# A change to a kernel

A Trainium2 kernel in raw Bass. Each change is traced through the code before it is run; then its result is given, and at the end why.

## The inputs

From the reference program:

~~~python
D_MODEL = 1024
BATCH = 1
SEQ = 256
DEPTH = 2
DEC_BATCH = 8
DEC_SEQ = 4
PAST_LEN = 1024
PAGE_SIZE = 128
N_EVEN = (DEPTH + 1) // 2
N_ODD = DEPTH // 2
EPS = 1e-6
D_A = D_MODEL // 2
CONV_A_WIDTH = 31
GDN_HEADS = 4
GDN_DK = 128
GDN_DV = 128
GDN_CONV = 4
GDN_CHUNK = 64
QKV_W = GDN_HEADS * (2 * GDN_DK + GDN_DV)
IN_AB = 2 * D_A + QKV_W + GDN_HEADS * GDN_DV + 2 * GDN_HEADS
C_PATTERNS = ((128, 1), (512, 4), (2048, 16))
N_GROUPS = len(C_PATTERNS)
C_HEADS = 8
C_HD = D_MODEL // C_HEADS
ROT_DIM = C_HD // 4
ROPE_THETA = 500000.0
ATT_BLOCK = 128
IN_C = 3 * N_GROUPS * C_HEADS * C_HD
PEER_HEADS = 8
N_KEYS = 128
N_EXPERTS = N_KEYS * N_KEYS
PEER_TOPK = 16
PEER_DKEY = 128
PEER_HALF = PEER_DKEY // 2
PEER_BLOCK = 128
PLE_DIM = 256
kernel_name = 'hybrid_conv_delta_dilated_peer_decode_step'
~~~

The reference program's inputs, by name, type and shape:

~~~text
x_prompt: float32 [1, 256, 1024]
x_sample: float32 [8, 4, 1024]
state_conv_a: float32 [1, 8, 30, 512]
state_conv_qkv: float32 [1, 8, 3, 1536]
state_delta: float32 [1, 8, 4, 128, 128]
cache_kv_w128: float32 [1, 8, 128, 2, 8, 128]
cache_kv_w512: float32 [1, 8, 512, 2, 8, 128]
cache_kv_w2048: float32 [1, 8, 1024, 2, 8, 128]
p_prompt: float32 [2, 1, 256, 256]
p_sample: float32 [2, 8, 4, 256]
norm_mix: float32 [2, 1024]
norm_ffn: float32 [2, 1024]
norm_ple: float32 [2, 1024]
norm_final: float32 [1024]
w_in_ab: float32 [1, 1024, 3080]
conv_a_w: float32 [1, 31, 512]
conv_a_b: float32 [1, 512]
ln_a_g: float32 [1, 512]
ln_a_b: float32 [1, 512]
conv_qkv_w: float32 [1, 4, 1536]
a_log: float32 [1, 4]
dt_bias: float32 [1, 4]
gdn_norm_g: float32 [1, 128]
w_out_ab: float32 [1, 1024, 1024]
w_in_c: float32 [1, 1024, 9216]
w_out_c: float32 [1, 1024, 1024]
peer_wq: float32 [2, 1024, 1024]
peer_keys: float32 [2, 8, 2, 128, 64]
peer_u: float32 [2, 16384, 1024]
peer_v: float32 [2, 16384, 1024]
ple_gate: float32 [2, 1024, 1024]
ple_proj: float32 [2, 256, 1024]
~~~

## The kernel

This version passes the check below. Parts that the changes do not touch are left out, as marked.

~~~python
from contextlib import ExitStack
import numpy as np
import concourse.bass as bass
from concourse import mybir
F32 = mybir.dt.float32
U32 = mybir.dt.uint32
ALU = mybir.AluOpType
ACT = mybir.ActivationFunctionType
AX_X = mybir.AxisListType.X
D = 1024
KC = D // 128
SEQ, DEC_B, DEC_T = 256, 8, 4
PAST = 1024
NS = DEC_B * DEC_T
NTOK = SEQ + NS
# ... lines 16 to 25 left out
PATTERNS = ((128, 1), (512, 4), (2048, 16))
NG, CH, HD = 3, 8, 128
# ... lines 28 to 30 left out
PH, NKEY, TOPK = 8, 128, 16
SLOTS = PH * TOPK
PLE = 256
ATT_SCALE = HD ** -0.5
class Chain:
    def __init__(self, eng, sem):
        self.eng, self.sem, self.n = eng, sem, 0
    def step(self, ins):
        self.n += 1
        ins.then_inc(self.sem, 1)
    def settle(self, lag=0):
        if self.n - lag > 0:
            self.eng.wait_ge(self.sem, self.n - lag)
    def __call__(self, ins):
        self.step(ins)
        self.settle()
class Phase:
# ... lines 48 to 55 left out
    def sb(self, name, shape, dt=F32):
        return self.ctx.enter_context(self.nc.sbuf_tensor(f"{self.name}_{name}", shape, dt))
    def ps(self, name, shape):
        return self.ctx.enter_context(self.nc.psum_tensor(f"{self.name}_{name}", shape, F32))
    def sem(self, name):
        self.sems.append(self.nc.alloc_semaphore(f"{self.name}_{name}"))
        return self.sems[-1]
def broadcast_rows(dram_row, n, parts=128):
    return bass.AP(tensor=dram_row.tensor, offset=dram_row.offset, ap=[[0, parts], [1, n]])
def over(ap, axis, n):
    pat = [list(p) for p in ap.ap]
    pat.insert(axis, [0, n])
    return bass.AP(tensor=ap.tensor, offset=ap.offset, ap=pat)
def shape_constants():
# ... lines 70 to 72 left out
    tok = np.concatenate([np.arange(SEQ), PAST + np.tile(np.arange(DEC_T), DEC_B), np.zeros(96)])
    inv = 1.0 / (np.float32(THETA) ** (np.arange(0, ROT, 2, dtype=np.float32) / np.float32(ROT)))
    ang = (tok.astype(np.float32)[:, None] * inv.astype(np.float32)[None, :]).astype(np.float32)
    cos, sin = np.cos(ang.astype(np.float64)), np.sin(ang.astype(np.float64))
    cc = np.concatenate([cos, cos, -sin, sin], 1)
    c["rope"] = cc.reshape(3, 128, 64).transpose(1, 0, 2).reshape(128, 192)
    c["four"] = np.tile(np.eye(32), (4, 1))
    c["iota"] = np.tile(np.arange(16.0), (128, 1))
    g = []
    for size in (CHUNK, DEC_T):
        same = i[:, None] // size == i[None, :] // size
        g += [same & (i[:, None] <= i[None, :]), same, same & (i[:, None] > i[None, :])]
    for lev in range(6):
        s = 1 << lev
        g.append((i[:, None] // (2 * s) == i[None, :] // (2 * s))
                 & (i[:, None] % (2 * s) >= s) & (i[None, :] % (2 * s) < s))
    c["gdn"] = np.stack([m.astype(float) for m in g], 1).reshape(128, -1)
    c["owner"] = np.repeat((i[:32, None] // DEC_T == np.arange(DEC_B)[None]).astype(float), 1, 1)
    c["owner"] = np.tile(c["owner"], (4, 1))
    m = np.full((128, 2, NG, SEQ), NEG)
    for it in range(2):
        rel = (it * 128 + i)[:, None] - np.arange(SEQ)[None]
        for gi, (win, dil) in enumerate(PATTERNS):
            m[:, it, gi][(rel >= 0) & (rel % dil == 0) & (rel // dil <= win // dil)] = 0
    c["band"] = m.reshape(128, -1)
    s = np.full((128, 2, 7 * 128 + 3 * NS), NEG)
    for p in range(128):
        b4, t = p // 32, p % DEC_T
# ... lines 101 to 112 stand in the diff
    with ExitStack() as ctx:
        P = Phase(nc, ctx, name)
        gain_b, sq, st = P.sb("gain", [128, D]), P.sb("sq", [128, 3, D]), P.sb("st", [128, 3, 3])
        pt = [P.ps(f"pt{t}", [128, KC * 128]) for t in range(3)] if hT is not None else None
        gain_in, mean_ready, root_ready, rows_ready, cols_ready, stored, steps = (
            P.sem(s) for s in ("gain_in", "mean_ready", "root_ready", "rows_ready", "cols_ready", "stored",
                               "dve_steps"))
        hT_done = P.sem("hT_done")
        with nc.Block() as block:
            @block.sync
            def _(sp):
                sp.dma_start(gain_b[:], broadcast_rows(gain, D)).then_inc(gain_in, 16)
                if out is not None:
                    for t, (o, p) in enumerate(TILES):
                        sp.wait_ge(rows_ready, t + 1)
                        sp.dma_start(out[t], h[0:p, t, :]).then_inc(stored, 16)
                    sp.wait_ge(stored, 48)
            @block.scalar
            def _(act):
                act.wait_ge(mean_ready, 1)
                nc.scalar.activation(st[:, :, 1], st[:, :, 0], ACT.Sqrt).then_inc(root_ready, 1)
                if hT is not None:
                    for t, (o, p) in enumerate(TILES):
                        act.wait_ge(cols_ready, t + 1)
                        nc.scalar.activation(
                            hT[:, :, o:o + p], pt[t][:, 0:KC * 128].rearrange("q (k c) -> q k c", k=KC)[:, :, 0:p],
                            ACT.Copy).then_inc(hT_done, 1)
            @block.vector
            def _(dve):
# ... lines 142 to 148 left out
                nc.vector.tensor_scalar(st[:, :, 0], st[:, :, 0], 1.0 / D, EPS, ALU.mult, ALU.add).then_inc(
# ... lines 150 to 157 left out
            if hT is not None:
                @block.tensor
                def _(pe):
                    for t, (o, p) in enumerate(TILES):
                        pe.wait_ge(rows_ready, t + 1)
                        for k in range(KC):
                            last = nc.tensor.transpose(pt[t][:, k * 128:k * 128 + p],
                                                       h[0:p, t, k * 128:(k + 1) * 128], K["ident"][0:p, 0:p])
                        last.then_inc(cols_ready, 1)
BANKS = 6
def linear_phase(nc, name, K, xT, w, kc, width, rows, consume, on="vector", ring=3, extra_sb=None,
# ... lines 169 to 171 left out
    with ExitStack() as ctx:
        P = Phase(nc, ctx, name)
# ... lines 174 to 176 left out
        w_in = [P.sem(f"w_in{r}") for r in range(ring)]
        product_ready, bank_free, steps = P.sem("product_ready"), P.sem("bank_free"), P.sem("steps")
# ... lines 179 to 183 left out
        with nc.Block() as block:
            @block.sync
            def _(sp):
                for c, (c0, n) in enumerate(chunks):
                    if c >= ring:
                        sp.wait_ge(product_ready, done_by[c - ring])
                    sp.dma_start(wt[:, c % ring, :, 0:n], wv[:, :, c0:c0 + n]).then_inc(w_in[c % ring], 16)
# ... lines 191 to 217 left out
def add_rows_phase(nc, name, K, xT, w):
    x = K["x"]
    def consume(eng, c, part, acc, ch, ex):
        o, p = TILES[part]
        cols = x[0:p, part, c * 512:(c + 1) * 512]
# ... lines 223 to 227 left out
    linear_phase(nc, name, K, xT, w, KC, width, False, consume, on="scalar")
def conv_phase(nc, name, K, T, zT, mixT, conv, cache_out):
    with ExitStack() as ctx:
        P = Phase(nc, ctx, name)
# ... lines 232 to 243 left out
        p_hist, p_w = P.ps("p_hist", [128, 1024]), P.ps("p_w", [128, 512])
# ... lines 245 to 247 left out
        dve_steps, tail_ready, tail_copied, stored = (
            P.sem(s) for s in ("dve_steps", "tail_ready", "tail_copied", "stored"))
# ... lines 250 to 252 left out
        mark = {}
        with nc.Block() as block:
            @block.vector
            def _(dve):
# ... lines 257 to 284 left out
                def conv_taps(taps, tiles, pad, smp, wt, acc, bias):
                    for k in range(taps):
                        for c in range(tiles):
                            for part in range(2):
                                if k:
                                    ch.settle(lag=2 * tiles - 1)
                                if part == 0:
                                    src, dst = pad[:, c, k:k + SEQ], acc[:, c, 0:SEQ]
                                else:
                                    src = smp[:, c, :, k:k + DEC_T]
                                    dst = acc[:, c, SEQ:].rearrange("p (b t) -> p b t", b=DEC_B)
# ... lines 296 to 337 left out
            def _(sp):
                st = T["state_conv_a"][0].rearrange("b r c -> (b r) c")
# ... lines 340 to 359 left out
            def _(pe):
# ... lines 361 to 383 left out
                for n in range(4):
                    pe.wait_ge(dve_steps, mark["sum", n])
                    pe.wait_ge(tail_copied, 4)
                    src = ca if n == 0 else tmp
                    for c in range(4):
                        dst = p_sum[:, 0:NTOK] if n < 2 else p_sum[:, c * 512:c * 512 + NTOK]
# ... lines 390 to 393 left out
            def _(act):
                nc.scalar.activation(zT[:, 4:8, :], zT[:, 4:8, :], ACT.Sigmoid).then_inc(sig_ready, 1)
                for r in range(4):
                    act.wait_ge(tail_ready, r + 1)
                    src = p_sum[0:62 if r == 0 else 35, r * 512:(r + 1) * 512]
                    dst = tail_a[:] if r == 0 else tail_q[:, (r - 1) * 512:r * 512]
# ... lines 400 to 405 left out
                for c in range(4):
                    nc.scalar.activation(mixT[:, c, :], ca[:, c, :], ACT.Silu, scale=wa[:, c, 32:33],
                                         bias=wa[:, c, 33:34]).then_inc(silu_ready, 1)
# ... lines 409 to 412 left out
def delta_phase(nc, name, K, T, hT, zT, conv, mixT, cache_out):
# ... lines 414 to 435 left out
    with ExitStack() as ctx:
        P = Phase(nc, ctx, name)
# ... lines 438 to 453 left out
        S, vn, vs = P.sb("S", [128, 4, 128]), P.sb("v_new", [128, 4, 128]), P.sb("v_new_s", [NS, 4, 128])
# ... lines 455 to 458 left out
        bank = [P.ps(f"bank{i}", [128, 512]) for i in range(8)]
        loaded, dve_steps, act_steps, stored = (P.sem(s) for s in ("loaded", "dve_steps", "act_steps", "stored"))
        turn = {"gates": P.sem("gate_turn"), "main": P.sem("main_turn")}
        turn.update({t: P.sem(f"tile{t}_turn") for t in range(3)})
        heads = [b[:].rearrange("q (h c) -> q h c", h=4) for b in bank]
        ident = K["ident"]
# ... lines 465 to 480 left out
        with nc.Block() as block:
# ... lines 482 to 621 left out
            def _(dve):
                ch = Chain(dve, dve_steps)
                V = nc.vector
                TT, TS, STT = V.tensor_tensor, V.tensor_scalar, V.scalar_tensor_tensor
# ... lines 626 to 748 left out
        P = Phase(nc, ctx, name)
        rows = P.sb("rows", [128, 2 * PH, 64])
# ... lines 751 to 754 left out
            def _(sp):
                sp.dma_start(rows[:], keys.rearrange("h c m k -> m (h c) k")).then_inc(loaded, 16)
            @block.tensor
            def _(pe):
                pe.wait_ge(loaded, 16)
                for h in range(PH):
                    last = nc.tensor.transpose(pt[:, h * 128:(h + 1) * 128], rows[:, 2 * h:2 * h + 2, :],
                                               K["ident"][:])
                last.then_inc(ready, 1)
            @block.scalar
            def _(act):
                act.wait_ge(ready, 1)
                nc.scalar.activation(keysT[:], pt[:].rearrange("p (h m) -> p h m", h=PH), ACT.Copy).then_inc(copied, 1)
# ... lines 768 to 778 left out
    before = {l: sum(halves[:i]) for i, l in enumerate(loops)}
# ... lines 780 to 785 left out
        P = Phase(nc, ctx, name)
        NH2 = 2 * PH
        iota = P.sb("iota", [128, 16])
        sc = P.sb("scores", [128, NH2, NKEY])
# ... lines 790 to 800 left out
        dots, weights = P.sb("dots", [128, 3, SLOTS]), P.sb("weights", [128, 3, SLOTS])
# ... lines 802 to 804 left out
        ps = [P.ps("scores_p", [128, NH2 * NKEY]), P.ps("scores_s", [128, 1024])]
# ... lines 806 to 808 left out
        consts_in, dve_steps, score_ready, exp_ready, gelu_ready, idx_copied, issued = (
            P.sem(n) for n in ("consts_in", "dve_steps", "score_ready", "exp_ready", "gelu_ready", "idx_copied",
                               "issued"))
# ... lines 812 to 817 left out
        mark = {}
# ... lines 819 to 943 left out
                def exps(g):
                    act.wait_ge(dve_steps, mark["exp", g])
                    A(be[:, g, 0:heads[g]], be[:, g, 0:heads[g]], ACT.Exp).then_inc(exp_ready, 1)
# ... lines 947 to 970 left out
                def scores(g):
                    o, p = TILES[g]
                    for n in range(2 * PH):
                        r = slice(n % 2 * 64, n % 2 * 64 + 64)
                        q, m = (slice(0, 128), n) if g < 2 else (slice(n // 4 * 32, n // 4 * 32 + 32), n % 4)
                        last = nc.tensor.matmul(score(g, m)[q, :], qT[r, n // 2, o:o + p], keysT[r, n // 2, :],
                                                start=True, stop=True)
                    last.then_inc(score_ready, 1)
# ... lines 979 to 1012 left out
            def _(sp):
                sp.dma_start(iota[:], T["c_iota"]).then_inc(consts_in, 16)
                sp.dma_start(four[:], T["c_four"]).then_inc(consts_in, 16)
                for q in range(4):
                    sp.dma_start(h_s[32 * q:32 * q + 32, :], h[0:NS, 2, :]).then_inc(consts_in, 16)
# ... lines 1018 to 1034 left out
def ple_phase(nc, name, K, T, layer):
    x, hT = K["x"], K["hT"]
    with ExitStack() as ctx:
        P = Phase(nc, ctx, name)
        pr, pT = P.sb("p_rows", [128, 3, PLE]), P.sb("pT", [128, 2, NTOK])
# ... lines 1040 to 1044 left out
        pt_ready, pT_ready, acc_ready, gate_ready, acc_free, dve_steps = (
# ... lines 1046 to 1049 left out
            def _(sp):
                sp.dma_start(pr[:, 0:2, :], T["p_prompt"][layer, 0].rearrange("(t p) d -> p t d", p=128)).then_inc(p_in, 16)
                sp.dma_start(pr[0:NS, 2, :], T["p_sample"][layer].rearrange("b t d -> (b t) d")).then_inc(p_in, 16)
                sp.dma_start(wp[:], T["ple_proj"][layer].rearrange("(k p) n -> p k n", p=128)).then_inc(wp_in, 16)
                for c in range(2):
                    sp.dma_start(wg[:, c, :, :], T["ple_gate"][layer].rearrange("(k p) n -> p k n", p=128)
                                 [:, :, c * 512:(c + 1) * 512]).then_inc(wg_in[c], 16)
# ... lines 1057 to 1094 left out
            def _(dve):
                ch = Chain(dve, dve_steps)
                for n, (c, t) in enumerate(jobs):
                    p = TILES[t][1]
                    dve.wait_ge(gate_ready, n + 1)
                    ch(nc.vector.tensor_tensor(sg[0:p, n % 2, :], sg[0:p, n % 2, :], acc[n % 2][0:p, 1, :], ALU.mult))
                    xs = x[0:p, t, c * 512:(c + 1) * 512]
                    nc.vector.tensor_tensor(xs, xs, sg[0:p, n % 2, :], ALU.add).then_inc(acc_free, 1)
def tail(nc, K, T, layer, phases=99, stop=99):
    h, hT = K["h"], K["hT"]
    norm_phase(nc, f"nf{layer}", K, T["norm_ffn"][layer:layer + 1, :], h, hT)
    with ExitStack() as ctx:
        P = Phase(nc, ctx, f"peer{layer}")
# ... lines 1108 to 1114 left out
def qkv_phase(nc, name, K, T, qP, kP, vP, qS, kS, vS, cache_out):
    hT = K["hT"]
# ... lines 1117 to 1123 left out
    with ExitStack() as ctx:
        P = Phase(nc, ctx, name)
        wt = P.sb("w", [128, WR, KC, 512])
        rope = P.sb("rope", [128, 3, 2, ROT])
        rows = P.sb("rows", [128, 4, 4, HD])
# ... lines 1129 to 1132 left out
        rope_in, product_ready, copied, dve_steps, roped, turned_ready, turned_out, stored = (
# ... lines 1134 to 1136 left out
        with nc.Block() as block:
            @block.sync
            def _(sp):
                sp.dma_start(rope[:], T["c_rope"].rearrange("p (t a r) -> p t a r", t=3, a=2)).then_inc(rope_in, 16)
                for c in range(chunks):
                    if c >= WR:
                        sp.wait_ge(product_ready, 3 * (c - WR + 1))
                    sp.dma_start(wt[:, c % WR, :, :], w[:, :, c * 512:(c + 1) * 512]).then_inc(w_in[c % WR], 16)
            @block.gpsimd
            def _(pool):
                n_out = 0
                for n, (c, t) in enumerate(jobs):
                    kind, gi, half = c // 6, c % 6 // 2, c % 2
# ... lines 1150 to 1152 left out
                    if kind == 1:
                        pool.wait_ge(roped, turned.index(n) + 1)
                        src = rows[0:p, turned.index(n) % 4, :, :]
                    else:
                        pool.wait_ge(copied, n + 1)
                        src = (vP[:, t] if t < 2 else vS[:])[:, gi, half * 4:half * 4 + 4, :]
# ... lines 1159 to 1175 left out
            def _(pe):
                def turn(m):
                    n = turned[m]
                    o, p = TILES[jobs[n][1]]
                    pe.wait_ge(roped, m + 1)
                    if m >= 4:
                        pe.wait_ge(turned_out, m - 3)
                    for h in range(4):
                        last = nc.tensor.transpose(pt[m % 4][:, h * 128:h * 128 + p], rows[0:p, m % 4, h, :],
                                                   K["ident"][0:p, 0:p])
                    last.then_inc(turned_ready, 1)
# ... lines 1187 to 1201 left out
            def _(act):
                for n, (c, t) in enumerate(jobs):
# ... lines 1204 to 1207 left out
                    gi, half = c % 6 // 2, c % 2
                    if c < 12:
# ... lines 1210 to 1213 left out
                        dst = rows[0:p, n % 4, :, :]
                    else:
                        dst = (vP[:, t] if t < 2 else vS[:])[:, gi, half * 4:half * 4 + 4, :]
# ... lines 1217 to 1230 left out
            def _(dve):
# ... lines 1232 to 1235 left out
                for m, n in enumerate(turned):
# ... lines 1237 to 1244 left out
                    V.tensor_tensor(rows[0:p, m % 4, :, 0:ROT], a, b, ALU.add).then_inc(roped, 1)
def prompt_attention_phase(nc, name, K, T, qT, kT, v, mixT):
    units = [(h, it) for it in range(2) for h in range(CH)]
    with ExitStack() as ctx:
        P = Phase(nc, ctx, name)
        band = P.sb("band", [128, 2, NG, SEQ])
        s, pT = P.sb("s", [128, 2, NG, SEQ]), P.sb("pT", [128, 2, NG * 2, 128])
        st = P.sb("stats", [128, 2, 4])
        ps = [P.ps(f"scores{b}", [128, 1024]) for b in range(2)]
        pp = P.ps("turned", [128, 1024])
        po = [P.ps(f"out{b}", [128, 512]) for b in range(2)]
        band_in, score_ready, dve_steps, max_ready, exp_ready, norm_ready, turned, copied, out_ready, out_done = (
            P.sem(x) for x in ("band_in", "score_ready", "dve_steps", "max_ready", "exp_ready", "norm_ready",
                               "turned", "copied", "out_ready", "out_done"))
        with nc.Block() as block:
            @block.sync
            def _(sp):
                sp.dma_start(band[:], T["c_band"].rearrange("p (t g n) -> p t g n", t=2, g=NG)).then_inc(band_in, 16)
            @block.tensor
            def _(pe):
                def scores(n):
                    h, it = units[n]
                    if n >= 2:
                        pe.wait_ge(max_ready, n - 1)
                    for gi in range(NG):
                        last = nc.tensor.matmul(ps[n % 2][:, gi * SEQ:gi * SEQ + 128 * (it + 1)],
                                                qT[:, gi * CH + h, it * 128:(it + 1) * 128],
                                                kT[:, gi * CH + h, 0:128 * (it + 1)], start=True, stop=True)
                    last.then_inc(score_ready, 1)
                scores(0)
                for n, (h, it) in enumerate(units):
                    if n + 1 < len(units):
                        scores(n + 1)
                    pe.wait_ge(norm_ready, n + 1)
# ... lines 1279 to 1286 left out
                    if n >= 2:
                        pe.wait_ge(out_done, n - 1)
# ... lines 1289 to 1292 left out
                    last.then_inc(out_ready, 1)
            @block.vector
            def _(dve):
# ... lines 1296 to 1298 left out
                for n, (h, it) in enumerate(units):
                    w = 128 * (it + 1)
                    sv = s[:, n % 2, :, 0:w]
                    dve.wait_ge(score_ready, n + 1)
                    if n >= 2:
                        dve.wait_ge(turned, n - 1)
                    ch(V.scalar_tensor_tensor(out=sv, in0=ps[n % 2][:, 0:NG * SEQ].rearrange("p (g n) -> p g n", g=NG)[:, :, 0:w],
                                              scalar=ATT_SCALE, in1=band[:, it, :, 0:w], op0=ALU.mult, op1=ALU.add))
                    ch(V.tensor_reduce(st[:, n % 2, 0:1], sv, mybir.AxisListType.XY, ALU.max))
                    V.tensor_scalar(st[:, n % 2, 1:2], st[:, n % 2, 0:1], -1.0, None, ALU.mult).then_inc(max_ready, 1)
                    dve.wait_ge(exp_ready, n + 1)
                    ch(V.reciprocal(st[:, n % 2, 3:4], st[:, n % 2, 2:3]))
                    V.tensor_scalar(sv, sv, st[:, n % 2, 3:4], None, ALU.mult).then_inc(norm_ready, 1)
            @block.scalar
            def _(act):
                for n, (h, it) in enumerate(units):
                    sv = s[:, n % 2, :, 0:128 * (it + 1)]
                    act.wait_ge(max_ready, n + 1)
                    nc.scalar.activation(sv, sv, ACT.Exp, bias=st[:, n % 2, 1:2], accum_out=st[:, n % 2, 2:3]
                                         ).then_inc(exp_ready, 1)
                    act.wait_ge(turned, n + 1)
                    src = pp[:, 0:NG * 256].rearrange("p (g j n) -> p g j n", g=NG, j=2)[:, :, 0:it + 1, :]
                    if n >= 2:
                        act.wait_ge(out_ready, n - 1)
                    nc.scalar.activation(pT[:, n % 2].rearrange("p (g j) n -> p g j n", j=2)[:, :, 0:it + 1, :], src,
                                         ACT.Copy).then_inc(copied, 1)
                    act.wait_ge(out_ready, n + 1)
# ... lines 1326 to 1508 stand in the diff
        ("conv_a_s", (1, DEC_B, 30, D_A)), ("conv_qkv_s", (1, DEC_B, 3, QKV_W)),
        ("delta_s", (1, DEC_B, GH, GD, GD)), ("kv0_s", (1, DEC_B, 128, 2, CH, HD)),
        ("kv1_s", (1, DEC_B, 512, 2, CH, HD)), ("kv2_s", (1, DEC_B, PAST + DEC_T, 2, CH, HD))]
def build(nc, T, phases=99):
    with ExitStack() as ctx:
        P = Phase(nc, ctx, "all", clears=False)
        K = {"x": P.sb("x", [128, 3, D]), "ident": P.sb("ident", [128, 128]), "h": P.sb("h", [128, 3, D]),
             "hT": P.sb("hT", [128, KC, NTOK])}
        x, h, hT = K["x"], K["h"], K["hT"]
        mixT = P.sb("mixT", [128, KC, NTOK])
        x_in = P.sem("x_in")
        with nc.Block() as block:
            @block.sync
            def _(sp):
                sp.dma_start(K["ident"][:], T["c_ident"]).then_inc(x_in, 16)
                sp.dma_start(x[:, 0:2, :], T["x_prompt"][0].rearrange("(t p) d -> p t d", p=128)).then_inc(x_in, 16)
                sp.dma_start(x[0:NS, 2, :], T["x_sample"].rearrange("b t d -> (b t) d")).then_inc(x_in, 16)
                sp.wait_ge(x_in, 48)
        cache_out = P.sem("cache_out")
        norm_phase(nc, "n0", K, T["norm_mix"][0:1, :], h, hT)
        if phases == 1: return dump(nc, T, h)
        with ExitStack() as c2:
            P0 = Phase(nc, c2, "l0")
            zT, conv = P0.sb("zT", [128, 24, NTOK]), P0.sb("conv", [128, 12, NTOK])
            columns_phase(nc, "ab", K, hT, T["w_in_ab"][0], IN_AB - 8, zT)
            conv_phase(nc, "cv", K, T, zT, mixT, conv, cache_out)
            delta_phase(nc, "gd", K, T, hT, zT, conv, mixT, cache_out)
# ... lines 1536 to 1540 left out
        with ExitStack() as c2:
            P1 = Phase(nc, c2, "l1")
            qS, kS = P1.sb("qS", [128, NG * CH, NS]), P1.sb("kS", [128, NG * CH, NS])
            vS = P1.sb("vS", [NS, NG, CH, HD])
# ... lines 1545 to 1557 left out
        with nc.Block() as block:
            @block.sync
            def _(sp):
                sp.wait_ge(cache_out, 16 * NG * DEC_B)
def roll_cache(eng, T, gi, cache_out, samples=range(DEC_B)):
    src, dst = T[f"cache_kv_w{PATTERNS[gi][0]}"][0], T[f"out_kv{gi}_s"][0]
    keep = dst.shape[1] - DEC_T
    drop = src.shape[1] - keep
    for b in samples:
        eng.dma_start(dst[b, 0:keep].rearrange("r k h e -> r (k h e)"),
                      src[b, drop:].rearrange("r k h e -> r (k h e)")).then_inc(cache_out, 16)
def dump(nc, T, x):
    with nc.semaphore("dbg") as s, nc.Block() as block:
        @block.sync
        def _(sp):
            sp.dma_start(T["dbg"][:, 0:2, :], x[:, 0:2, :]).then_inc(s, 16)
            sp.dma_start(T["dbg"][0:NS, 2, :], x[0:NS, 2, :]).then_inc(s, 16)
            sp.wait_ge(s, 32)
# ... lines 1576 to 1581 left out
    T = {k: nc.dram_tensor(f"in_{k}", a.shape, mybir.dt.from_np(a.dtype), kind="ExternalInput").ap()
         for k, a in arrays.items()}
# ... lines 1584 to 1588 left out
~~~

## The check

Each version is built for the chip and then run in the instruction-level simulator with its race detector on. The run must end, and the outputs must be finite and agree with the reference within bounds. A version can fail by a data race, a semaphore race, a deadlock, NaN or inf, wrong values, a read of memory that it has not written, or a refusal by the build. The simulator fills memory that was never written with NaN and refuses most reads of bytes that still belong to an earlier tile.

## Change 1, to the kernel above

~~~diff
--- before.py
+++ after.py
@@ -101,12 +101,13 @@
         for bb in range(2):
             b = bb * 4 + b4
             s[p, bb, t:128] = 0
-            s[p, bb, 128 * (1 + t):128 * (2 + t)] = 0
-            s[p, bb, 640 + 64 * t:640 + 64 * t + 64] = 0
+            for k in range(1, 7):
+                s[p, bb, 128 * k + 32 * t:128 * k + 32 * t + 32] = 0
             s[p, bb, 896 + b * DEC_T:896 + b * DEC_T + t + 1] = 0
             for gi in (1, 2):
                 s[p, bb, 896 + gi * NS + b * DEC_T + t] = 0
     c["samp"] = s.reshape(128, -1)
+    c["spread"] = (i[:NS, None] == np.arange(DEC_B * 128)[None] // 32).astype(float)
     return {k: np.ascontiguousarray(v, dtype=np.float32) for k, v in c.items()}
 def norm_phase(nc, name, K, gain, h, hT=None, out=None):
     x = K["x"]
@@ -1326,183 +1327,287 @@
                     nc.scalar.activation(mixT[:, h, it * 128:(it + 1) * 128], po[n % 2][:, 0:128], ACT.Copy
                                          ).then_inc(out_done, 1)
 def sample_attention_phase(nc, name, K, T, qS, kS, vS, mixT):
-    KT, NB, NEWK = 7, 4, 3
-    WID = KT * 128 + NEWK * NS
+    KT, NB, NT = 7, 4, 8
+    WID = KT * 128 + NG * NS
+    LOADS = 1 + 2 * DEC_T
     caches = [T["cache_kv_w128"][0], T["cache_kv_w512"][0], T["cache_kv_w2048"][0]]
+    h, hT = K["h"], K["hT"]
+    q_rows, out_rows = h[0:NS, 0:2, :], h[:, 2, :]
+    flat = hT[:].rearrange("p k n -> p (k n)")
+    v_new, spread = flat[0:NG * NS, 0:D], flat[0:NS, D:2 * D]
     def key_tiles(dst, b, kv):
         c0, c1, c2 = (c[b, :, kv, :, :].rearrange("r h e -> r (h e)") for c in caches)
-        c1 = c1.rearrange("(r t) c -> r t c", t=4)
-        c2 = c2.rearrange("(r t) c -> r t c", t=16)
-        out = [(dst[:, 0, :], c0), (dst[:, 1:5, :], c1)]
-        for half in range(2):
-            out.append((dst[half * 64:half * 64 + 64, 5:7, :],
-                        c2[:, half:half + 3:2, :]))
+        c1 = c1.rearrange("(m j t) c -> t m j c", j=4, t=PATTERNS[1][1])
+        c2 = c2.rearrange("(m j t) c -> t m j c", j=2, t=PATTERNS[2][1])
+        out = [(dst[:, 0, :], c0)]
+        for t in range(DEC_T):
+            rows = slice(32 * t, 32 * t + 32)
+            out += [(dst[rows, 1:5, :], c1[t]), (dst[rows, 5:7, :], c2[t])]
         return out
     with ExitStack() as ctx:
         P = Phase(nc, ctx, name)
         kc, vc = P.sb("k_rows", [128, 2, KT, D]), P.sb("v_rows", [128, 2, KT, D])
-        kTc = P.sb("k_cols", [128, 2, D])
+        kTc = P.sb("k_cols", [128, 2, 512])
         mask = P.sb("mask", [128, 2, WID])
-        sT, s = P.sb("sT", [128, KT + NEWK, 128]), P.sb("s", [128, D])
-        pT, st = P.sb("pT", [128, KT + NEWK, 128]), P.sb("stats", [128, 4])
-        p_kt = [P.ps(f"keys{b}", [128, 1024]) for b in range(2)]
-        p_sc = P.ps("scores", [128, 512])
+        sT, s = P.sb("sT", [128, 2, NT, 128]), P.sb("s", [128, WID])
+        dots = P.sb("dots", [128, 2, 6, CH])
+        pT, st = P.sb("pT", [128, NT, 128]), P.sb("stats", [128, 4])
+        p_q = [P.ps(f"q_spread{g}", [128, 1024]) for g in range(2)]
         p_w = P.ps("wide", [128, 1024])
-        mask_in, keys_ready, keys_copied, col_ready, col_copied = (
-            P.sem(x) for x in ("mask_in", "keys_ready", "keys_copied", "col_ready", "col_copied"))
+        p_row = [p_w, p_q[0]]
+        p_kt, p_sc = P.ps("keys", [128, 512]), P.ps("scores", [128, 512])
+        const_in, qrow_ready, q_ready, keys_ready, keys_copied, col_ready, col_copied, dots_copied = (
+            P.sem(x) for x in ("const_in", "qrow_ready", "q_ready", "keys_ready", "keys_copied", "col_ready",
+                               "col_copied", "dots_copied"))
         k_in, v_in = ([P.sem(f"{x}{i}") for i in range(2)] for x in ("k_in", "v_in"))
-        new_ready, new_copied, row_ready, dve_steps, max_ready, exp_ready, norm_ready = (
-            P.sem(x) for x in ("new_ready", "new_copied", "row_ready", "dve_steps", "max_ready", "exp_ready",
-                               "norm_ready"))
-        back_ready, back_copied, out_ready, out_done, wide_copied, cols_ready = (
-            P.sem(x) for x in ("back_ready", "back_copied", "out_ready", "out_done", "wide_copied", "cols_ready"))
-        span = lambda k: slice(k * 128, k * 128 + 128) if k < KT else slice(896 + (k - KT) * NS, 896 + (k - KT + 1) * NS)
+        vnew_in, new_ready, new_copied, row_ready, dve_steps, exp_ready = (
+            P.sem(x) for x in ("vnew_in", "new_ready", "new_copied", "row_ready", "dve_steps", "exp_ready"))
+        back_ready, back_copied, out_ready, out_done, cols_ready = (
+            P.sem(x) for x in ("back_ready", "back_copied", "out_ready", "out_done", "cols_ready"))
+        cols = lambda b: slice(b % NB * 32, b % NB * 32 + 32)
+        mark = {}
         with nc.Block() as block:
+            @block.vector
+            def _(dve):
+                ch = Chain(dve, dve_steps)
+                V = nc.vector
+                def dot_products(b):
+                    dve.wait_ge(k_in[b % 2], 16 * LOADS * (b // 2 + 1))
+                    for g, (lo, hi) in enumerate(((1, 5), (5, 7))):
+                        rows = kc[:, b % 2, lo:hi, :]
+                        dve.wait_ge(q_ready, 2 * b + g + 1)
+                        ch.step(V.tensor_tensor(rows, rows, over(p_q[g][:], 1, hi - lo), ALU.mult))
+                        mark["q_used", b, g] = ch.n
+                    if b >= 2:
+                        dve.wait_ge(dots_copied, b - 1)
+                    for g, (lo, hi) in enumerate(((1, 5), (5, 7))):
+                        ch.settle(lag=1)
+                        ch.step(V.tensor_reduce(dots[:, b % 2, lo - 1:hi - 1, :],
+                                                kc[:, b % 2, lo:hi, :].rearrange("p j (h e) -> p j h e", h=CH),
+                                                AX_X, ALU.add))
+                    mark["dots", b] = ch.n
+                def maximum(bb):
+                    dve.wait_ge(row_ready, bb + 1)
+                    ch(V.scalar_tensor_tensor(out=s[:], in0=p_row[bb][:, 0:WID], scalar=ATT_SCALE,
+                                              in1=mask[:, bb, :], op0=ALU.mult, op1=ALU.add))
+                    ch(V.tensor_reduce(st[:, 0:1], s[:], AX_X, ALU.max))
+                    ch.step(V.tensor_scalar(st[:, 1:2], st[:, 0:1], -1.0, None, ALU.mult))
+                    mark["max", bb] = ch.n
+                def normalize(bb):
+                    dve.wait_ge(exp_ready, bb + 1)
+                    ch(V.reciprocal(st[:, 3:4], st[:, 2:3]))
+                    ch.step(V.tensor_scalar(s[:], s[:], st[:, 3:4], None, ALU.mult))
+                    mark["norm", bb] = ch.n
+                def take_out(bb):
+                    dve.wait_ge(out_ready, NB * (bb + 1))
+                    if bb:
+                        dve.wait_ge(cols_ready, bb)
+                    ch.step(V.tensor_copy(out_rows, p_w[:]))
+                    mark["out", bb] = ch.n
+                dve.wait_ge(const_in, 32)
+                for g in range(2):
+                    dve.wait_ge(qrow_ready, g + 1)
+                    ch.step(V.tensor_copy(q_rows[:, g, :], p_q[g][0:NS, :]))
+                mark["q_rows"] = ch.n
+                for b in range(5):
+                    dot_products(b)
+                maximum(0)
+                dot_products(5)
+                normalize(0)
+                dot_products(6)
+                dot_products(7)
+                maximum(1)
+                normalize(1)
+                take_out(0)
+                take_out(1)
+            @block.tensor
+            def _(pe):
+                mm = nc.tensor.matmul
+                def sample(b):
+                    def turn(half):
+                        if b or half:
+                            pe.wait_ge(keys_copied, 2 * b + half)
+                        for h in range(4):
+                            e = slice((half * 4 + h) * 128, (half * 4 + h + 1) * 128)
+                            last = nc.tensor.transpose(p_kt[:, h * 128:(h + 1) * 128], kc[:, b % 2, 0, e],
+                                                       K["ident"][:])
+                        last.then_inc(keys_ready, 1)
+                    def spread_q(g):
+                        pe.wait_ge(dve_steps, mark["q_used", b - 1, g] if b else mark["q_rows"])
+                        for c in range(2):
+                            e = slice(c * 512, c * 512 + 512)
+                            last = mm(p_q[g][:, e], spread[:, b * 128:(b + 1) * 128], q_rows[:, g, e],
+                                      start=True, stop=True)
+                        last.then_inc(q_ready, 1)
+                    def scores(half):
+                        pe.wait_ge(keys_copied, 2 * b + half + 1)
+                        if half == 0 and b:
+                            pe.wait_ge(col_copied, b)
+                            if b == NB:
+                                pe.wait_ge(new_copied, 1)
+                        for h in range(4):
+                            hh = half * 4 + h
+                            last = mm(p_sc[:, hh * 4:hh * 4 + 4],
+                                      kTc[:, half, h * 128:(h + 1) * 128], qS[:, hh, 4 * b:4 * b + 4],
+                                      start=True, stop=True)
+                        last.then_inc(col_ready, 1)
+                    pe.wait_ge(k_in[b % 2], 16 * LOADS * (b // 2 + 1))
+                    turn(0)
+                    spread_q(0)
+                    turn(1)
+                    scores(0)
+                    spread_q(1)
+                    scores(1)
+                def new_rows(bb):
+                    pe.wait_ge(col_copied, NB * (bb + 1))
+                    for gi in range(NG):
+                        for h in range(CH):
+                            q = qS[:, gi * CH + h, 16 * bb:16 * bb + 16].rearrange("e (b t) -> e b t", t=DEC_T)
+                            dst = p_sc[gi * NS:(gi + 1) * NS, 128:256].rearrange("j (b h t) -> j b h t", b=NB, h=CH)
+                            last = mm(dst[:, :, h, :], kS[:, gi * CH + h, :], q, start=True, stop=True)
+                    last.then_inc(new_ready, 1)
+                def to_rows(bb):
+                    pe.wait_ge(new_copied, bb + 1)
+                    pe.wait_ge(col_copied, NB * (bb + 1))
+                    pe.wait_ge(dots_copied, NB * (bb + 1))
+                    for k in range(NT):
+                        r = 128 if k < KT else NG * NS
+                        last = nc.tensor.transpose(p_row[bb][:, k * 128:k * 128 + r], sT[0:r, bb, k, :],
+                                                   K["ident"][0:r, 0:r])
+                    last.then_inc(row_ready, 1)
+                def weights_back(bb):
+                    pe.wait_ge(dve_steps, mark["norm", bb])
+                    for k in range(NT):
+                        r = 128 if k < KT else NG * NS
+                        last = nc.tensor.transpose(p_row[bb][0:r, k * 128:k * 128 + 128],
+                                                   s[:, k * 128:k * 128 + r], K["ident"][:])
+                    last.then_inc(back_ready, 1)
+                def values(b):
+                    pe.wait_ge(back_copied, b // NB + 1)
+                    pe.wait_ge(v_in[b % 2], 16 * LOADS * (b // 2 + 1))
+                    if b == NB:
+                        pe.wait_ge(dve_steps, mark["out", 0])
+                    for c in range(2):
+                        e = slice(c * 512, c * 512 + 512)
+                        for k in range(NT):
+                            l, r = ((pT[:, k, cols(b)], vc[:, b % 2, k, e]) if k < KT else
+                                    (pT[0:NG * NS, k, cols(b)], v_new[:, e]))
+                            last = mm(p_w[cols(b), e], l, r, start=(k == 0), stop=(k == NT - 1))
+                    last.then_inc(out_ready, 1)
+                def to_columns(bb):
+                    pe.wait_ge(dve_steps, mark["out", bb])
+                    if bb:
+                        pe.wait_ge(out_done, bb)
+                    for h in range(CH):
+                        last = nc.tensor.transpose(p_q[1][:, h * 128:(h + 1) * 128],
+                                                   out_rows[:, h * 128:(h + 1) * 128], K["ident"][:])
+                    last.then_inc(cols_ready, 1)
+                for g in range(2):
+                    for h in range(CH):
+                        last = nc.tensor.transpose(p_q[g][0:NS, h * 128:(h + 1) * 128], qS[:, (g + 1) * CH + h, :],
+                                                   K["ident"][:])
+                    last.then_inc(qrow_ready, 1)
+                pe.wait_ge(const_in, 32)
+                for b in range(4):
+                    sample(b)
+                new_rows(0)
+                sample(4)
+                to_rows(0)
+                sample(5)
+                sample(6)
+                weights_back(0)
+                pe.wait_ge(vnew_in, 16 * NG)
+                values(0)
+                sample(7)
+                values(1)
+                new_rows(1)
+                values(2)
+                to_rows(1)
+                values(3)
+                weights_back(1)
+                values(4)
+                to_columns(0)
+                for b in (5, 6, 7):
+                    values(b)
+                to_columns(1)
+            @block.scalar
+            def _(act):
+                A = nc.scalar.activation
+                def keys(b):
+                    for half in range(2):
+                        act.wait_ge(keys_ready, 2 * b + half + 1)
+                        if b:
+                            act.wait_ge(col_ready, 2 * b + half - 1)
+                        A(kTc[:, half, :], p_kt[:], ACT.Copy).then_inc(keys_copied, 1)
+                    act.wait_ge(col_ready, 2 * b + 2)
+                    A(sT[:, b // NB, 0, cols(b)], p_sc[:, 0:32], ACT.Copy
+                      ).then_inc(col_copied, 1)
+                def take_dots(b):
+                    act.wait_ge(dve_steps, mark["dots", b])
+                    A(sT[:, b // NB, 1:KT, cols(b)].rearrange("p k (h t) -> p k h t", h=CH),
+                      over(dots[:, b % 2, :, :], 3, DEC_T), ACT.Copy).then_inc(dots_copied, 1)
+                def new_rows(bb):
+                    act.wait_ge(new_ready, bb + 1)
+                    A(sT[0:NG * NS, bb, KT, :], p_sc[0:NG * NS, 128:256], ACT.Copy).then_inc(new_copied, 1)
+                def exps(bb):
+                    act.wait_ge(dve_steps, mark["max", bb])
+                    A(s[:], s[:], ACT.Exp, bias=st[:, 1:2], accum_out=st[:, 2:3]).then_inc(exp_ready, 1)
+                def weights(bb):
+                    act.wait_ge(back_ready, bb + 1)
+                    if bb:
+                        act.wait_ge(out_ready, NB)
+                    A(pT[:, 0:KT, :], p_row[bb][:, 0:KT * 128].rearrange("p (k n) -> p k n", k=KT), ACT.Copy)
+                    A(pT[0:NG * NS, KT, :], p_row[bb][0:NG * NS, KT * 128:NT * 128], ACT.Copy
+                      ).then_inc(back_copied, 1)
+                def to_mix(bb):
+                    act.wait_ge(cols_ready, bb + 1)
+                    dst = mixT[:, :, SEQ + 16 * bb:SEQ + 16 * bb + 16].rearrange("e h (b t) -> e h b t", t=DEC_T)
+                    src = p_q[1][:].rearrange("e (g b h t) -> e g h b t", g=CH, b=NB, h=CH)
+                    for h in range(CH):
+                        last = A(dst[:, h], src[:, h, h], ACT.Copy)
+                    last.then_inc(out_done, 1)
+                keys(0)
+                for b in (1, 2, 3):
+                    keys(b)
+                    take_dots(b - 1)
+                new_rows(0)
+                keys(4)
+                take_dots(3)
+                keys(5)
+                take_dots(4)
+                exps(0)
+                keys(6)
+                take_dots(5)
+                weights(0)
+                keys(7)
+                take_dots(6)
+                new_rows(1)
+                take_dots(7)
+                exps(1)
+                weights(1)
+                to_mix(0)
+                to_mix(1)
             @block.sync
             def _(sp):
-                sp.dma_start(mask[:], T["c_samp"].rearrange("p (b n) -> p b n", b=2)).then_inc(mask_in, 16)
+                sp.dma_start(spread, T["c_spread"]).then_inc(const_in, 16)
+                sp.dma_start(mask[:], T["c_samp"].rearrange("p (b n) -> p b n", b=2)).then_inc(const_in, 16)
                 for b in range(DEC_B):
                     if b >= 2:
-                        sp.wait_ge(keys_ready, KT * (b - 1))
+                        sp.wait_ge(keys_ready, 2 * (b - 1))
+                        sp.wait_ge(dve_steps, mark["dots", b - 2])
                     for to, frm in key_tiles(kc[:, b % 2], b, 0):
                         sp.dma_start(to, frm).then_inc(k_in[b % 2], 16)
             @block.gpsimd
             def _(pool):
+                pool.wait_ge(k_in[0], 16 * LOADS)
+                for gi in range(NG):
+                    pool.dma_start(v_new[gi * NS:(gi + 1) * NS, :], vS[:, gi].rearrange("j h e -> j (h e)")
+                                   ).then_inc(vnew_in, 16)
                 for b in range(DEC_B):
                     if b >= 2:
                         pool.wait_ge(out_ready, b - 1)
                     for to, frm in key_tiles(vc[:, b % 2], b, 1):
                         pool.dma_start(to, frm).then_inc(v_in[b % 2], 16)
-            @block.tensor
-            def _(pe):
-                mm = nc.tensor.matmul
-                group = lambda k: 0 if k == 0 else (1 if k < 5 else 2)
-                tiles = [(b, k) for b in range(DEC_B) for k in range(KT)]
-                def turn(n):
-                    b, k = tiles[n]
-                    if k == 0:
-                        pe.wait_ge(k_in[b % 2], 64 * (b // 2 + 1))
-                    if n >= 2:
-                        pe.wait_ge(keys_copied, n - 1)
-                    if n == NB * KT + 1:
-                        pe.wait_ge(out_done, 1)
-                    for h in range(CH):
-                        last = nc.tensor.transpose(p_kt[n % 2][:, h * 128:(h + 1) * 128],
-                                                   kc[:, b % 2, k, h * 128:(h + 1) * 128], K["ident"][:])
-                    last.then_inc(keys_ready, 1)
-                turn(0)
-                for bb in range(2):
-                    for b in range(bb * NB, bb * NB + NB):
-                        for k in range(KT):
-                            n = b * KT + k
-                            if n + 1 < len(tiles):
-                                turn(n + 1)
-                            pe.wait_ge(keys_copied, n + 1)
-                            if n:
-                                pe.wait_ge(col_copied, n)
-                            if n == NB * KT:
-                                pe.wait_ge(new_copied, 1)
-                            for h in range(CH):
-                                q = qS[:, group(k) * CH + h, 4 * b:4 * b + 4]
-                                last = mm(p_sc[:, h * 4:h * 4 + 4], kTc[:, n % 2, h * 128:(h + 1) * 128], q,
-                                          start=True, stop=True)
-                            last.then_inc(col_ready, 1)
-                    pe.wait_ge(col_copied, (bb + 1) * NB * KT)
-                    for gi in range(NG):
-                        for h in range(CH):
-                            q = qS[:, gi * CH + h, 16 * bb:16 * bb + 16].rearrange("e (b t) -> e b t", t=4)
-                            dst = p_sc[0:NS, gi * 128:(gi + 1) * 128].rearrange("j (b h t) -> j b h t", b=4, h=CH)
-                            last = mm(dst[:, :, h, :], kS[:, gi * CH + h, :], q, start=True, stop=True)
-                    last.then_inc(new_ready, 1)
-                    pe.wait_ge(new_copied, bb + 1)
-                    if bb:
-                        pe.wait_ge(wide_copied, bb)
-                    for k in range(KT + NEWK):
-                        r = 128 if k < KT else NS
-                        last = nc.tensor.transpose(p_w[:, span(k)], sT[0:r, k, :], K["ident"][0:r, 0:r])
-                    last.then_inc(row_ready, 1)
-                    pe.wait_ge(norm_ready, bb + 1)
-                    for half in range(2):
-                        ks = range(0, 8) if half == 0 else range(8, KT + NEWK)
-                        if half:
-                            pe.wait_ge(back_copied, 2 * bb + 1)
-                        for k in ks:
-                            r = 128 if k < KT else NS
-                            last = nc.tensor.transpose(p_w[0:r, (k % 8) * 128:(k % 8) * 128 + 128], s[:, span(k)],
-                                                       K["ident"][:])
-                        last.then_inc(back_ready, 1)
-                    pe.wait_ge(back_copied, 2 * bb + 2)
-                    for b4 in range(NB):
-                        b = bb * NB + b4
-                        pe.wait_ge(v_in[b % 2], 64 * (b // 2 + 1))
-                        c = slice(b4 * 32, b4 * 32 + 32)
-                        for half in range(2):
-                            for k in range(KT + NEWK):
-                                cols = slice(half * 512, half * 512 + 512)
-                                if k < KT:
-                                    l, r = pT[:, k, c], vc[:, b % 2, k, cols]
-                                else:
-                                    l, r = pT[0:NS, k, c], vS[:, k - KT, half * 4:half * 4 + 4, :]
-                                last = mm(p_w[c, cols], l, r, start=(k == 0), stop=(k == KT + NEWK - 1))
-                        last.then_inc(out_ready, 1)
-                    pe.wait_ge(wide_copied, bb + 1)
-                    for h in range(CH):
-                        last = nc.tensor.transpose(p_kt[1][:, h * 128:(h + 1) * 128],
-                                                   s[:, h * 128:(h + 1) * 128], K["ident"][:])
-                    last.then_inc(cols_ready, 1)
-            @block.vector
-            def _(dve):
-                ch = Chain(dve, dve_steps)
-                V = nc.vector
-                dve.wait_ge(mask_in, 16)
-                for bb in range(2):
-                    for b in range(bb * NB, bb * NB + NB):
-                        for k in range(KT):
-                            n = b * KT + k
-                            dve.wait_ge(keys_ready, n + 1)
-                            if n >= 2:
-                                dve.wait_ge(col_ready, n - 1)
-                            V.tensor_copy(kTc[:, n % 2, :], p_kt[n % 2][:]).then_inc(keys_copied, 1)
-                    dve.wait_ge(row_ready, bb + 1)
-                    sw = s[:, 0:WID]
-                    ch(V.scalar_tensor_tensor(out=sw, in0=p_w[:, 0:WID], scalar=ATT_SCALE, in1=mask[:, bb, :],
-                                              op0=ALU.mult, op1=ALU.add))
-                    ch(V.tensor_reduce(st[:, 0:1], sw, AX_X, ALU.max))
-                    V.tensor_scalar(st[:, 1:2], st[:, 0:1], -1.0, None, ALU.mult).then_inc(max_ready, 1)
-                    dve.wait_ge(exp_ready, bb + 1)
-                    ch(V.reciprocal(st[:, 3:4], st[:, 2:3]))
-                    V.tensor_scalar(sw, sw, st[:, 3:4], None, ALU.mult).then_inc(norm_ready, 1)
-                    dve.wait_ge(out_ready, NB * (bb + 1))
-                    V.tensor_copy(s[:], p_w[:]).then_inc(wide_copied, 1)
-            @block.scalar
-            def _(act):
-                A = nc.scalar.activation
-                for bb in range(2):
-                    if bb:
-                        act.wait_ge(row_ready, bb)
-                    for b in range(bb * NB, bb * NB + NB):
-                        for k in range(KT):
-                            act.wait_ge(col_ready, b * KT + k + 1)
-                            A(sT[:, k, b % NB * 32:b % NB * 32 + 32], p_sc[:, 0:32], ACT.Copy).then_inc(col_copied, 1)
-                    act.wait_ge(new_ready, bb + 1)
-                    A(sT[0:NS, KT:, :], p_sc[0:NS, 0:NEWK * 128].rearrange("j (g n) -> j g n", g=NEWK), ACT.Copy
-                      ).then_inc(new_copied, 1)
-                    act.wait_ge(max_ready, bb + 1)
-                    A(s[:, 0:WID], s[:, 0:WID], ACT.Exp, bias=st[:, 1:2], accum_out=st[:, 2:3]).then_inc(exp_ready, 1)
-                    act.wait_ge(back_ready, 2 * bb + 1)
-                    if bb:
-                        act.wait_ge(out_ready, NB)
-                    A(pT[:, 0:KT, :], p_w[:, 0:KT * 128].rearrange("p (k n) -> p k n", k=KT), ACT.Copy)
-                    A(pT[0:NS, KT, :], p_w[0:NS, KT * 128:(KT + 1) * 128], ACT.Copy).then_inc(back_copied, 1)
-                    act.wait_ge(back_ready, 2 * bb + 2)
-                    A(pT[0:NS, KT + 1:, :], p_w[0:NS, 0:256].rearrange("p (k n) -> p k n", k=2), ACT.Copy
-                      ).then_inc(back_copied, 1)
-                    act.wait_ge(cols_ready, bb + 1)
-                    dst = mixT[:, :, SEQ + 16 * bb:SEQ + 16 * bb + 16].rearrange("e h (b t) -> e h b t", t=4)
-                    src = p_kt[1][:].rearrange("e (g b h t) -> e g h b t", g=CH, b=4, h=CH)
-                    for h in range(CH):
-                        last = A(dst[:, h], src[:, h, h], ACT.Copy)
-                    last.then_inc(out_done, 1)
 OUTS = [("y_p", (1, SEQ, D)), ("y_s", (DEC_B, DEC_T, D)), ("conv_a_p", (1, 1, 30, D_A)),
         ("conv_qkv_p", (1, 1, 3, QKV_W)), ("delta_p", (1, 1, GH, GD, GD)),
         ("kv0_p", (1, 1, 128, 2, CH, HD)), ("kv1_p", (1, 1, SEQ, 2, CH, HD)), ("kv2_p", (1, 1, SEQ, 2, CH, HD)),
~~~

### Trace

1. Hunks.
- Hunk 1: new mask `samp` (tiles 1 to 6, columns `32*t..32*t+32`); new constant `spread`, [32, 1024].
- Hunk 2, head: `key_tiles` gives `LOADS` = 9 DMAs; `q_rows`, `out_rows` alias `h`; `v_new`, `spread` alias `hT`; new `sT`, `s`, `dots`, `pT`; PSUM `p_q[0..1]`, `p_w`, `p_kt`, `p_sc`; `p_row = [p_w, p_q[0]]`.
- Hunk 2, body: new programs for vector, tensor, scalar, and changed ones for sync, gpsimd; of the old semaphores `mask_in`, `max_ready`, `norm_ready`, `wide_copied` go.

2. PSUM space: 2+2+2+1+1 = 8 banks, exactly full. SBUF: `kc` and `vc` stay at 57,344 bytes each; `kTc` loses 4,096, `sT` gains 3,072, `pT` loses 1,024, `dots` adds 384. The total shrinks.

3. Aliases. `flat` has 8×288 = 2304 columns; `v_new` takes 0:1024 and `spread` 1024:2048, disjoint and in range. Both are written by DMA before use (`vnew_in` 48, `const_in` 32). `q_rows` is written by the copies before `mark["q_rows"]`. How `T` receives `c_spread`, and whether `h`, `hT` are dead here, is in lines left out.

4. Values. Partition p of a score row is (b4, h, t), matching `cols(b)` and column `hh*4+t`. For `c1`, "(m j t)" with j=4, t=4 gives 512/16 = 32 values of m; partition 32t+m of tile j holds row 16m+4j+t, the rows congruent to t mod 4. For `c2`, 1024/32 = 32; the rows are congruent to t mod 16. `spread[j, b*128+p]` is 1 for j = 4b + p//32, so partition p gets the query of token p//32. The mask keeps columns 32t..32t+32 for query t. These agree. New keys sit at 896+gi·32, width 96, total 992 = `WID`.

5. DMA counts. `k_in[b%2]` reaches 144·(b//2+1); sample b+2 is issued only after `keys_ready >= 2(b+1)` and `mark["dots", b]`, so no mixed count. `v_in` is guarded by `out_ready >= b-1`. `const_in` is awaited only at its full 32.

6. Marks: q_rows=2; sample b (0..4): q_used = 4b+3, 4b+4, dots = 4b+6. maximum(0): 23..25. Sample 5: 26..29. normalize(0): 30, 31. Sample 6: 32..35. Sample 7: 36..39. maximum(1): 40..42. normalize(1): 43, 44. out: 45, 46. `settle(lag=1)` before the first reduce waits for the first product, before the second for the second product. Both in-place reads are ordered.

7. Deadlock? The order by hand: `to_rows(0)` needs `dots_copied` 4, from `take_dots(3)` after `keys(4)`, which needs only `sample(4)`. `sample(6)` needs `k_in` after mark 22 and `q_used` 26, 27, which follow maximum(0), reachable. `keys_copied` 13 comes from `keys(6)`, after `exps(0)` (mark 25). `weights_back(0)` needs 31, which needs `exp_ready` 1. `values(0)` needs `weights(0)`, after `take_dots(5)` (29). `dot_products(7)` needs `dots_copied` 6, present. `values(2)` needs a load behind `out_ready` 1. `values(4)` needs mark 45, which needs `out_ready` 4 and normalize(1). `take_out(1)` needs `cols_ready` 1, issued before `values(5..7)`. No cycle forms.

8. `p_kt` and `kTc`. `turn(half)` waits `keys_copied >= 2b+half`, the previous copy out. The copy into `kTc[:, half]` waits `col_ready >= 2b+half-1`, which is `scores(half)` of sample b-1. Ordered both ways.

9. `p_sc`, one bank. `scores(0)` waits `col_copied >= b`; the read waits `col_ready >= 2b+2`. `new_rows(0)` waits `col_copied` 4, sample 4 waits `new_copied` 1, `new_rows(1)` waits `col_copied` 8. In `new_rows` the outputs start at partitions 0, 32, 64 with 32 columns of weights, legal column tiles by the Trainium skill, "TensorE: Matmul & The Clock Gate".

10. `p_w` as `p_row[0]`. `to_rows(0)` writes, maximum(0) reads after `row_ready`, `weights_back(0)` waits mark 31, `weights(0)` reads after `back_ready`. Its first activation has no increment; the second carries `back_copied`, on the scalar queue, and `values(0..3)` wait on it. `take_out(0)` waits `out_ready` 4, when the tensor engine is not writing `p_w`, since `values(4)` waits mark 45. Groups in `values` use separate quadrants with `start=(k == 0)`.

11. `p_q[0]` as `p_row[1]`. Last reader before `to_rows(1)`: the product at mark 36. `to_rows(1)` waits `dots_copied` 8, from `take_dots(7)`, which waited mark 39, and the reduces settled on 36 and 37. Closed through that chain. `p_q[1]` in `to_columns(0)` waits mark 45, beyond 37; `to_columns(1)` waits `out_done` 1.

12. Spread matmuls. For b=0 both wait mark 2, both copies out of `p_q`. Later ones wait `q_used[b-1, g]`. The vector product has one PSUM input, with a zero step in a free dimension, which the Trainium skill, "PSUM — Partial Sum Buffer", allows as a single PSUM tensor input.

13. `s` and `st`. maximum(1) overwrites `s`; its last reader is `weights_back(0)` on the tensor engine. maximum(1) waits `row_ready` 2, attached to the last transpose of `to_rows(1)`, issued later; matmuls complete in program order by the same PSUM page. The in-place scale at 31 precedes by the settle on 36. `st[:, 1:2]` and `st[:, 2:3]`: `exps(0)` finished before 30, and `exps(1)` waits mark 42, after the reciprocal at 30 settled. maximum(0)'s unsettled step 25 writes only column 1.

14. `dots`. Writer waits `dots_copied >= b-1`, the copy of sample b-2; the reader waits `mark["dots", b]`. A count of 4b+6 needs both reduces. `sT` has a half per batch, so no reuse; tile 7 is written and read on partitions 0:96 only. `pT` in `weights(1)` waits `out_ready` 4; tile 7 also 0:96. `weights(bb)` reads `p_row[bb][0:96, 896:1024]`, all written by `weights_back`.

15. `kc` reload. Sample b overwrites slot b%2 after both turns (`keys_ready >= 2(b-1)`) and the reduces of b-2. Tile 0 is read by the tensor engine while tiles 1 to 6 are multiplied in place; the bytes are disjoint. `out_rows` is rewritten after `cols_ready` 1. The DMA filling `v_new` goes SBUF to SBUF from gpsimd, no PSUM and no cast.

16. Removed waits: `mask_in` becomes `const_in`; `max_ready`, `norm_ready`, `wide_copied` become marks 25/42, 31/44, 45/46, each awaited. `mark` is filled by the vector block, traced first, before the others read it.

17. Weighing. No printed access lacks an order, counts agree, the mask matches the new layout, and no wait cycle appears. The riskiest new access is `to_rows(1)` writing `p_q[0]`, closed by `pe.wait_ge(dots_copied, NB * (bb + 1))` through `take_dots(7)`. The version should pass.

Verdict before the run: it passes the check (chance of passing: 77 in 100).

### Result

The version passed the check.

## Why change 1 passed

A near version failed with a data race:

~~~text
PsumBankConflict: PSUM bank conflict (core 0): Activation READ(sa_scores) and the earlier PE WRITE(sa_scores) both use PSUM bank 7, partitions 0-31, and nothing orders them: the earlier instruction is PE instruction #2404 and engine Activation is only synchronized with PE instructions through #2396.
Prior Instruction I-7329 :  PE Matmult out=[dt.float32@sa_scores_set+156:[[512, 32], [32, 4], [1, 4]]] in=[dt.float32@l1_qS_set+224:[[768, 128], [1, 16]], dt.float32@l1_kS_set+224:[[768, 128], [1, 32]]] start_tensor_calc=True stop_tensor_calc=True tile_size=(128, 32) tile_position=(0, 0) 
[cut]
~~~

From that version to this one:

~~~diff
--- before.py
+++ after.py
@@ -1442,9 +1442,11 @@
                     def scores(half):
                         pe.wait_ge(keys_copied, 2 * b + half + 1)
-                        if half == 0 and b >= 2:
-                            pe.wait_ge(col_copied, b - 1)
+                        if half == 0 and b:
+                            pe.wait_ge(col_copied, b)
+                            if b == NB:
+                                pe.wait_ge(new_copied, 1)
                         for h in range(4):
                             hh = half * 4 + h
-                            last = mm(p_sc[:, b % 2 * 32 + hh * 4:b % 2 * 32 + hh * 4 + 4],
+                            last = mm(p_sc[:, hh * 4:hh * 4 + 4],
                                       kTc[:, half, h * 128:(h + 1) * 128], qS[:, hh, 4 * b:4 * b + 4],
                                       start=True, stop=True)
@@ -1458,6 +1460,5 @@
                     scores(1)
                 def new_rows(bb):
-                    if bb:
-                        pe.wait_ge(new_copied, bb)
+                    pe.wait_ge(col_copied, NB * (bb + 1))
                     for gi in range(NG):
                         for h in range(CH):
@@ -1540,5 +1541,5 @@
                         A(kTc[:, half, :], p_kt[:], ACT.Copy).then_inc(keys_copied, 1)
                     act.wait_ge(col_ready, 2 * b + 2)
-                    A(sT[:, b // NB, 0, cols(b)], p_sc[:, b % 2 * 32:b % 2 * 32 + 32], ACT.Copy
+                    A(sT[:, b // NB, 0, cols(b)], p_sc[:, 0:32], ACT.Copy
                       ).then_inc(col_copied, 1)
                 def take_dots(b):
~~~

The most fragile place is `p_sc`, a single PSUM bank shared by the `scores` matmuls, the `new_rows` matmuls (columns 128:256) and two ScalarE copies. The deciding rule is in the Trainium skill, "PSUM — Partial Sum Buffer": two engines on one bank × quadrant collide even at disjoint columns, so the guard must go by bank. The message applies the same rule.

The near version's `new_rows` waited only `if bb:`, so `new_rows(0)` started with no wait. The named write is `sa_scores_set+156`, which is 128 + 7×4, on 32 partitions, with `qS` and `kS` at +224, which is 7×32. That is `new_rows(0)` with gi = 0, h = 7. The Activation read is not printed. It is likely sample 3's score copy in `keys(3)`, which waits only `col_ready` 8. The ids fit: #2404 lies eight past #2396, and gi = 0 has eight matmuls.

The passing version opens `new_rows` with `pe.wait_ge(col_copied, NB * (bb + 1))`. The matmuls start only after 4, then 8, score copies have finished reading the bank. The copy that follows waits `new_ready`. The pass is a simulator result; the chip was not run.

The trace in hindsight. The forecast was right. Step 9 decided it, with `new_rows` waiting on `col_copied` 4 and 8, the wait the near version lacked. Step 17 ranked `to_rows(1)` riskiest; the run points to `p_sc`.

Step 14 is false for late samples: "A count of 4b+6" holds for b = 0 to 4; samples 5, 6 and 7 have marks 29, 35 and 39, as step 6 gives.

Step 12 credits the PSUM page with allowing a zero step; the page states only the one-PSUM-input limit. Step 3 rested on left-out lines for `c_spread` and for `h`, `hT` being free. The pass settles both for the build and the simulator.

To carry over. When several matmul groups and engine copies are packed into column ranges of one PSUM tile, check that each group's first matmul, including the first loop trip, waits for the last read of that bank and quadrant, whatever columns it touched.
